# A change to a kernel

A Trainium2 kernel in raw Bass. Each change is traced through the code before it is run; then its result is given, and at the end why.

## The inputs

From the reference program:

~~~python
D_MODEL = 1024
BATCH = 1
SEQ = 1024
DEPTH = 1
DEC_BATCH = 8
DEC_SEQ = 1
PAST_LEN = 512
PAGE_SIZE = 128
HEAD_DIM = 64
DIL_GROUPS = ((128, 1), (512, 4), (2048, 16))
HEADS_PER_GROUP = 4
N_ATTN_HEADS = HEADS_PER_GROUP * len(DIL_GROUPS)
ATTN_W = N_ATTN_HEADS * HEAD_DIM
ATTN_OUT_W = HEADS_PER_GROUP * HEAD_DIM
STRIDE_STEPS = 128
CHUNK = 128
SG_GROUPS = 4
SG_GROUP_W = 128
SG_W = SG_GROUPS * SG_GROUP_W
D_FF = -(-8 * D_MODEL // (3 * 256)) * 256
IN_W = 3 * ATTN_W + 2 * SG_W + 2 * D_MODEL
EPS = 1e-6
SCALE = HEAD_DIM ** -0.5
NEG = -1e30
kernel_name = 'gated_dilated_attn_gmlp_decoder_step'
_drawn_inputs = setup_inputs
def setup_inputs(seed: int = 0) -> dict:
    key = jax.random.key(seed)
    ks = jax.random.split(key, 24)
    f32 = jnp.float32
    def nrm(k, shape, scale):
        return jax.random.normal(k, shape, f32) * scale
    def gain(k, shape):
        return 1.0 + 0.05 * jax.random.normal(k, shape, f32)
    cache_len = [min(w, PAST_LEN) for (w, _) in DIL_GROUPS]
    return {
        'x_prompt': nrm(ks[0], (BATCH, SEQ, D_MODEL), 1.0),
        'x_sample': nrm(ks[1], (DEC_BATCH, DEC_SEQ, D_MODEL), 1.0),
        'cache_win0': nrm(ks[2], (DEPTH, DEC_BATCH, cache_len[0], 2, HEADS_PER_GROUP, HEAD_DIM), 1.0),
        'cache_win1': nrm(ks[3], (DEPTH, DEC_BATCH, cache_len[1], 2, HEADS_PER_GROUP, HEAD_DIM), 1.0),
        'cache_win2': nrm(ks[4], (DEPTH, DEC_BATCH, cache_len[2], 2, HEADS_PER_GROUP, HEAD_DIM), 1.0),
        'g_mix_pre': gain(ks[5], (DEPTH, D_MODEL)),
        'g_mix_post': gain(ks[6], (DEPTH, D_MODEL)),
        'g_ffn_pre': gain(ks[7], (DEPTH, D_MODEL)),
        'g_ffn_post': gain(ks[8], (DEPTH, D_MODEL)),
        'w_in': nrm(ks[9], (DEPTH, D_MODEL, IN_W), D_MODEL ** -0.5),
        'ln_v_g': gain(ks[10], (DEPTH, SG_W)),
        'ln_v_b': nrm(ks[11], (DEPTH, SG_W), 0.02),
        'w_sg': nrm(ks[12], (DEPTH, SG_GROUPS, CHUNK, CHUNK), 0.5 * CHUNK ** -0.5),
        'b_sg': 1.0 + nrm(ks[13], (DEPTH, SG_GROUPS, CHUNK), 0.1),
        'w_proj_attn': nrm(ks[14], (DEPTH, ATTN_OUT_W, D_MODEL), ATTN_OUT_W ** -0.5),
        'w_proj_sg': nrm(ks[15], (DEPTH, SG_W, D_MODEL), SG_W ** -0.5),
        'w_out': nrm(ks[16], (DEPTH, D_MODEL, D_MODEL), D_MODEL ** -0.5),
        'w_gate': nrm(ks[17], (DEPTH, D_MODEL, D_FF), D_MODEL ** -0.5),
        'w_up': nrm(ks[18], (DEPTH, D_MODEL, D_FF), D_MODEL ** -0.5),
        'w_down': nrm(ks[19], (DEPTH, D_FF, D_MODEL), D_FF ** -0.5),
    }
def setup_inputs(seed=0):
    import zlib
    import numpy as np
    out = dict(_drawn_inputs(seed))
    spreads = {}
    factors = {'ln_v_b': 2.759}
    for name, (base, spread) in spreads.items():
        noise = np.random.default_rng([zlib.crc32(name.encode()), seed]).standard_normal(out[name].shape)
        drawn = base * np.exp(spread * noise) if base else spread * noise
        out[name] = __import__('jax').numpy.asarray(drawn.astype(out[name].dtype))
    for name, factor in factors.items():
        out[name] = (out[name] * factor).astype(out[name].dtype)
    return out
~~~

## The kernel

This version passes the check below. Parts that the changes do not touch are left out, as marked.

~~~python
from contextlib import ExitStack
import concourse.bass as bass
from concourse import mybir
ALU = mybir.AluOpType
ACT = mybir.ActivationFunctionType
F32 = mybir.dt.float32
F32R = mybir.dt.float32r
BF16 = mybir.dt.bfloat16
I32 = mybir.dt.int32
P = 128
D = 1024
KD = D // P
SEQ = 1024
NS = 8
NT = SEQ + NS
TG = NT // 3
HD = 64
SLOTS = 4
GROUPS = 3
AW = 768
# ... lines 21 to 27 left out
CKEYS = (128, 128, 32)
# ... lines 29 to 40 left out
FG = 4
# ... lines 42 to 50 left out
        self.eng, self.sem, self.n, self.term = eng, sem, 0, 0
# ... lines 52 to 63 left out
def build(nc, A, O):
    ctx = ExitStack()
    sem = lambda name: ctx.enter_context(nc.semaphore(name))
    base = (nc.sbuf_base + 31) // 32 * 32
    RB = KD * NT * 4
    R = [base + RB * i for i in range(5)]
    W = base + 5 * RB
    R4 = base + 4 * RB
    X = R4 + RB
    W = nc.sbuf_usable_end // 32 * 32 - 6 * 4096
    XEND = W
    def at(name, shape, dt, off):
        n = 4 if dt in (F32, F32R, I32) else 2
        for s in shape[1:]:
            n *= s
        assert off + n <= nc.sbuf_usable_end, (name, off, n)
        return nc.alloc_sbuf_tensor_at(name, shape, dt, offset=off), off + (n + 31) // 32 * 32
    with ctx:
# ... lines 82 to 84 left out
        h_hi, _ = at("h_hi", [P, KD, NT], F32R, R[0])
        h_lo, _ = at("h_lo", [P, KD, NT], F32R, R[1])
        xT, _ = at("xT", [P, KD, NT], F32, R[0])
        oa_hi, _o = at("oa_hi", [P, 2, NT], F32R, R[1])
        oa_lo, _o = at("oa_lo", [P, 2, NT], F32R, _o)
        pt, _o = at("pt", [P, 4, TG], F32, _o)
        f_hi, _ = at("f_hi", [P, KD, NT], F32R, R[1])
        mb, _ = at("mb", [P, KD, NT], F32, R[2])
        m_hi, _ = at("m_hi", [P, KD, NT], F32R, R[2])
        f_lo, _ = at("f_lo", [P, KD, NT], F32R, R[2])
        uv, _ = at("uv", [P, 8, NT], F32, R[3])
        ob_hi, _o = at("ob_hi", [P, 4, NT], F32R, R[3])
        ob_lo, _ = at("ob_lo", [P, 4, NT], F32R, _o)
        m_lo, _ = at("m_lo", [P, KD, NT], F32R, R[3])
        y2, _ = at("y2", [P, KD, NT], F32, R[3])
        g_pre, _o = at("g_pre", [P, D], F32, R[2])
        lnvg, _o = at("lnvg", [P, SGW], F32, _o)
        lnvb, _o = at("lnvb", [P, SGW], F32, _o)
        bsg, _o = at("bsg", [P, 4, P], F32, _o)
        wsg, _o = at("wsg", [P, 4, P], F32, _o)
        wsT, _o = at("wsT", [P, 4, P], F32, _o)
        vc, _o = at("vc", [P, 4, P], F32, _o)
        vt, _o = at("vt", [P, SGW], F32, _o)
        mixt, _o = at("mixt", [P, 4, P], F32, _o)
        w00, _o = at("w00", [NS, 8], F32, _o)
        vw, _o = at("vw", [NS, SGW], F32, _o)
        iot, _o = at("iot", [P, 256], I32, _o)
        iom, _o = at("iom", [P, 256], I32, _o)
        gpack, _o = at("gpack", [24, P], F32, _o)
        assert _o <= R[3]
        oaT, _o = at("oaT", [P, 2, NT], F32, R[3])
        pr, _o = at("pr", [P, 2, 1152], F32, _o)
        prT, _o = at("prT", [P, 9, P], F32, _o)
        qst, _o = at("qst", [P, 2, 2, GROUPS, P], F32, _o)
        otok, _o = at("otok", [P, 2, P], F32, _o)
        gt, _o = at("gt", [P, 2, TG], F32, _o)
        m_now, _o = at("m_now", [P, 4, P], BF16, _o)
        assert _o <= R[4]
        cv, _o = at("cv", [P, 24, 256], F32, R[3] + 2 * NT * 4)
        assert _o <= R[4]
        qk, _o = at("qk", [P, 6, NT], F32, R4)
        vtok, _o = at("vtok", [P, 25, P], F32, _o)
        kst, _ = at("kst", [P, 16, P], F32, _o)
        vT, VTO = at("vT", [P, GROUPS, NT], F32, _o)
        ga, _ = at("ga", [P, KD, NT], F32, R4)
        y1, _ = at("y1", [P, KD, NT], F32, R4)
        a_hi, _o = at("a_hi", [P, FG, NT], F32R, R4)
        a_lo, _ = at("a_lo", [P, FG, NT], F32R, _o)
        xin = [at(f"xin{i}", [P, D], F32, R4 + 4096 * i)[0] for i in range(8)]
        xins, _ = at("xins", [P, D], F32, X)
        m_main, _o = at("m_main", [P, 7, P], BF16, VTO)
        m_edge, _o = at("m_edge", [P, 32, 7], BF16, _o)
        m_far, _o = at("m_far", [P, 2, 256], BF16, _o)
        e_now, _o = at("e_now", [P, 32, 4], BF16, _o)
        ident, _o = at("ident", [P, P], F32, _o)
        ones, _o = at("ones", [P, P], F32, _o)
        gains, _o = at("gains", [P, 3, KD], F32, _o)
# ... lines 142 to 149 stand in the diff
        spT, _o = at("spT", [P, 6, 32], F32, _o)
# ... lines 151 to 156 stand in the diff
        xres, _ = at("xres", [P, D], F32, X)
        acc, _o = at("acc", [P, 3, TG], F32, X + 6 * TG * 4)
        diag, _o = at("diag", [P, 3, P], F32, _o)
        sq, _o = at("sq", [P, 2, TG], F32, _o)
        assert _o <= VTO, (_o, VTO)
        diag2, _ = at("diag2", [P, 3, P], F32, VTO)
        r2, _ = at("r2", [P, 3, TG], F32, X + 6 * TG * 4)
        yt, _ = at("yt", [P, 8, D], F32, R4)
        yts, _ = at("yts", [NS, D], F32, X)
        bank = [nc.alloc_psum_tensor(f"bank{i}", [P, 512], F32) for i in range(3)]
        psA = nc.alloc_psum_tensor("psA", [P, 512], F32)
        psB = nc.alloc_psum_tensor("psB", [P, 512], F32)
        psC = nc.alloc_psum_tensor("psC", [P, 512], F32)
        psT = [nc.alloc_psum_tensor(f"psT{i}", [P, 512], F32) for i in range(2)]
# ... lines 171 to 178 stand in the diff
        free = [sem(f"bank_free{i}") for i in range(3)]
        dve_s, act_s, pool_s = sem("dve_step"), sem("act_step"), sem("pool_step")
        x_in = [sem(f"x_landed{i}") for i in range(9)]
        gpre_in, small_in, gains_in = sem("g_pre_landed"), sem("small_landed"), sem("gains_landed")
        ident_s, masks_s, gains_t, gains_s = sem("ident_done"), sem("masks_done"), sem("gains_turned"), sem("gains_done")
        x_sq, x_v, x_sd, x_g, x_h, x_t, x_hi, x_lo = [sem("x_" + s) for s in (
            "squared", "var", "sd", "gained", "scaled", "turned", "hi", "lo")]
        uv_s = sem("uv_copied")
        tril_s, ws_t, ws_c = sem("w_sg_masked"), sem("w_sg_turned"), sem("w_sg_copied")
        ln_u, ln_v, ln_t, ln_var, ln_sd, ln_n, ln_mix, ln_o, ln_hi, ln_lo, ln_w, ln_wt = [sem("ln_" + s) for s in (
            "gelu_u", "gelu_v", "turned", "var", "sd", "normalised", "mixed", "gated", "hi", "lo", "weighted", "wturned")]
        sgv_out = sem("sg_v_stored")
        kv_t, kv_d = sem("kv_turned"), sem("kv_stored")
        kv_c = [sem("kv_copied_act"), sem("kv_copied_dve")]
# ... lines 193 to 202 stand in the diff
        xr_in = [sem(f"x_again{i}") for i in range(9)]
        xr_t = sem("x_again_turned")
        xr_c = [sem("x_again_copied_act"), sem("x_again_copied_dve")]
        y1_s, y1_q, y1_a = sem("y1_copied"), sem("y1_squared"), sem("y1_summed")
        n_s, n_v, n_sd, n_d, n_b = [[sem(f"norm{i}_{name}") for i in range(3)] for name in ("sum", "var", "sd", "diag", "spread")]
        r2_s = sem("norm1_copied")
        iota_s, far_s = sem("iota_done"), sem("m_far_started")
        x1_t, x1_s, x1_q, x1_a = sem("x1_term"), sem("x1_done"), sem("x1_squared"), sem("x1_summed")
        f_t, f_h, f_l = sem("f_scaled"), sem("f_hi"), sem("f_lo")
        ff_sg, ff_h, ff_l = sem("ff_silu"), sem("ff_hi"), sem("ff_lo")
        y2_q, y2_a = sem("y2_squared"), sem("y2_sq_summed")
        z_t, z_turn, z_out = sem("z_term"), sem("z_turned"), sem("z_stored")
        z_s = [sem("z_done_dve"), sem("z_done_pool")]
        z_c = [sem("z_copied_act"), sem("z_copied_dve")]
        block = ctx.enter_context(nc.Block())
        tgc = [slice(TG * t, TG * t + TG) for t in range(3)]
        NOFF = (0, P, TG - P)
# ... lines 220 to 223 left out
        def _(sp):
            w_in = A["w_in"][0]
            def load_w(u, par, src, kc):
                if not isinstance(u, int) or u >= 2:
                    sp.wait_ge(w_lo_s, u - 1)
                sp.dma_start(w_raw[par][:].rearrange("p (k c) -> p k c", k=kc), src).then_inc(w_in_s[par], 16)
            xp = A["x_prompt"][0].rearrange("(t p) d -> t p d", p=P)
            xs = A["x_sample"].rearrange("b s d -> (b s) d")
            for t in range(8):
                sp.dma_start(xin[t][:], xp[t]).then_inc(x_in[t], 16)
                if t == 0:
                    sp.dma_start(g_pre[:], A["g_mix_pre"][0:1, :].broadcast_to([P, D])).then_inc(gpre_in, 16)
                if t in (2, 3):
                    load_w(t - 2, t - 2, chunks(w_in, 0, 8, U_COL + P * (t - 2), P), 8)
            sp.dma_start(xins[0:NS, :], xs).then_inc(x_in[8], 16)
            for j, n in enumerate(("g_mix_post", "g_ffn_pre", "g_ffn_post")):
                sp.dma_start(gpack[8 * j:8 * j + 8, :], A[n][0].rearrange("(k p) -> k p", p=P)).then_inc(gains_in, 16)
            sp.dma_start(lnvg[:], A["ln_v_g"][0:1, :].broadcast_to([P, SGW])).then_inc(small_in, 16)
            sp.dma_start(lnvb[:], A["ln_v_b"][0:1, :].broadcast_to([P, SGW])).then_inc(small_in, 16)
            sp.dma_start(bsg[:].rearrange("p g t -> p (g t)"),
                         A["b_sg"].rearrange("l g t -> l (g t)").broadcast_to([P, SGW])).then_inc(small_in, 16)
            sp.dma_start(wsg[:], A["w_sg"][0].rearrange("g t s -> t g s")).then_inc(small_in, 16)
# ... lines 246 to 257 left out
            def store_kv(pair):
                sp.wait_ge(kv_c[0], 6 * (pair + 1))
                sp.wait_ge(kv_c[1], 5 * (pair + 1))
                for g, name in enumerate(("kv_prompt_g0", "kv_prompt_g1", "kv_prompt_g2")):
                    for kv in range(2):
                        dst = O[name][0, 0, :, kv, 2 * pair:2 * pair + 2, :].rearrange("s h d -> s (h d)")
                        src = vtok if kv else kst
                        for half in ((0, 1) if g == 2 else (1,)):
                            for r in range(4):
                                if kv:
# ... lines 268 to 270 left out
                                if g == 0:
                                    sp.dma_start(dst[r:P:4, :], src[96:128, tile, :]).then_inc(kv_d, 16)
                                else:
                                    first = 512 * half if g == 2 else 0
                                    sp.dma_start(dst[first + r:first + 512:4, :], src[:, tile, :]).then_inc(kv_d, 16)
            load_qkv(0)
            for i in range(4):
                u = U0["pb"] + i
                load_w(u, u % 2, chunks(A["w_proj_sg"][0], 0, 4, 256 * i, 256), 4)
                if i == 1:
                    sp.wait_ge(ln_n, 9)
                    sp.dma_start(O["sg_v_sample"][0, :, 0, :], vt[0:NS, :]).then_inc(sgv_out, 16)
# ... lines 283 to 285 left out
                load_w(u, u % 2, chunks(w_in, 0, 8, GB_COL + P * i, P), 8)
            load_qkv(1)
            for i in range(4):
                u = U0["gb1"] + i
                load_w(u, u % 2, chunks(w_in, 0, 8, GB_COL + P * (4 + i), P), 8)
                if i == 1:
# ... lines 292 to 302 stand in the diff
                load_w(u, u % 2, chunks(w_in, 0, 8, GA_COL + P * i, P), 8)
                if i == 1:
# ... lines 305 to 316 stand in the diff
            for i in range(2):
                u = U0["pa"] + i
                load_w(u, u % 2, chunks(A["w_proj_attn"][0], 0, 2, 512 * i, 512), 2)
            def x_again(t):
                rows, dst = (P, xre[t]) if t < 8 else (NS, xres)
                sp.dma_start(dst[0:rows, :], xp[t] if t < 8 else xs).then_inc(xr_in[t], 16)
            for i in range(8):
                u = U0["wo"] + i
                load_w(u, u % 2, chunks(A["w_out"][0], 0, 8, P * i, P), 8)
                if i == 1:
                    sp.wait_ge(m_l, 24)
# ... lines 328 to 331 left out
            with sp.Fori(0, ROUNDS) as i:
# ... lines 333 to 346 left out
            for q, t in enumerate(Z_ORDER):
                sp.wait_ge(z_c[0], min(2 * q + 2, q + 6))
                if q >= 5:
                    sp.wait_ge(z_c[1], q - 4)
                dst, src = (yp[t], yt[:, t, :]) if t < 8 else (O["y_sample"].rearrange("b s d -> (b s) d"), yts[:])
                sp.dma_start(dst, src).then_inc(z_out, 16)
            sp.wait_ge(z_out, 144)
            sp.wait_ge(kv_d, 16 * 64)
            sp.wait_ge(s_out, 48)
            sp.wait_ge(sgv_out, 16)
        @block.tensor
        def _(pe):
            mm = nc.tensor.matmul
            def turn(out, in_):
                k = in_.shape[0]
                return nc.tensor.transpose(out, in_, ident[0:k, 0:k])
# ... lines 363 to 366 left out
            def job(m, par, b, tg, kc, width, hi, lo, out=None, wait=True, aside=None):
                if wait:
                    pe.wait_ge(free[tg], m + 1)
# ... lines 370 to 385 left out
            def pair(U, M, hi, lo, after_pair, before=None, aside={}):
                for n in range(6):
# ... lines 388 to 392 left out
                    if n >= 3:
                        pe.wait_ge(free[(n - 3) // 2], M + (n - 3) % 2 + 2)
                    elif after_pair:
                        pe.wait_ge(free[(n + 3) // 2], M - 2 + (n + 3) % 2 + 2)
                    else:
                        pe.wait_ge(free[n], M + 1)
                    job(M + j, (U + j) % 2, 0, tg, 8, P, hi, lo, bank[n % 3], wait=False, aside=aside.get(n))
            def after_pair(M):
                return lambda tg: pe.wait_ge(free[(3 + tg) // 2], M + (3 + tg) % 2 + 2)
# ... lines 402 to 406 left out
            def first_pair(tg):
                for j in range(2):
# ... lines 409 to 412 left out
                    if n >= 3:
                        pe.wait_ge(free[(n - 3) // 2], (n - 3) % 2 + 2)
                    job(j, j, 0, tg, 8, P, h_hi, h_lo, bank[n % 3], wait=False)
            for t in range(9):
                src, rows = (xin[t], P) if t < 8 else (xins, NS)
# ... lines 418 to 427 left out
            turn(psC[:, 0:24], gpack[:, :]).then_inc(gains_t, 1)
            pe.wait_ge(tril_s, 4)
            for g in range(4):
                ins = turn(psT[0][:, P * g:P * g + P], wsg[:, g, :])
            ins.then_inc(ws_t, 1)
            for tg in range(3):
                pe.wait_ge(free[tg], 3)
# ... lines 435 to 437 left out
            def kv_turns(pair):
                for tg in range(3):
                    pe.wait_ge(free[tg], M0[f"qkv{pair}"] + 10)
                n = 0
                tiles = []
                for g in range(GROUPS):
                    tiles += [vT[:, g, 512 * hh + r:512 * hh + 512:4] for hh in range(2) for r in range(4)]
                    if g == 0:
                        tiles.append(vT[:, 0, 384:512])
                lots = [tiles[4 * a:4 * a + 4] for a in range(7)]
                keys = [qk[:, 3 + g, 256 * r + 128:256 * r + 256] for g in range(2) for r in range(4)]
# ... lines 449 to 459 stand in the diff
                pe.wait_ge(ln_v, c + 1)
                if c == 0:
                    pe.wait_ge(ws_c, 1)
                for g in range(4):
                    ins = turn(psT[0][0:n, P * g:P * g + P], vc[:, g, 0:n])
                ins.then_inc(ln_t, 1)
            def ln_mixing(c):
                if c == 0:
                    pe.wait_ge(ws_c, 1)
                if c < 8:
                    pe.wait_ge(ln_n, c + 1)
                    if c:
                        pe.wait_ge(ln_o, c)
                    for g in range(4):
                        ins = mm(psA[:, P * g:P * g + P], vt[:, P * g:P * g + P], wsT[:, g, :], start=True, stop=True)
                else:
                    pe.wait_ge(ln_w, 1)
                    pe.wait_ge(ln_o, 8)
                    for g in range(4):
                        ins = turn(psA[:, P * g:P * g + NS], vw[:, P * g:P * g + P])
# ... lines 480 to 493 left out
            def attention(pair, U, M):
                def scores(i, n):
                    r, hh, e = 2 * i + n // 4, n // 2 % 2, n % 2
                    N, T = 16 * pair + 8 * i + n, 8 * pair + 4 * i + n // 2
# ... lines 498 to 524 left out
                def pv(i, n):
                    r, hh, e = 2 * i + n // 4, n // 2 % 2, n % 2
                    N = 16 * pair + 8 * i + n
# ... lines 528 to 540 left out
                def oturn(i, t):
# ... lines 542 to 544 left out
                    turn(psO[:, 384:512], otok[:, t % 2, :]).then_inc(at_ot, 1)
                def gates(i, n):
                    for c in gate_chunks(n):
                        q, k = c // KD, c % KD
                        if k == 0:
                            if q % 3 == 0:
                                pe.wait_ge(w_lo_s, U + 2 * i + q // 3 + 1)
                            pe.wait_ge(free[q % 3], M + 2 * i + q // 3 + 1)
                            pe.wait_ge(free[(q - 2) % 3], M + 2 * i + (q - 2) // 3 + 2)
# ... lines 554 to 557 left out
                pe.wait_ge(kv_c[0], 6 * (pair + 1))
                pe.wait_ge(kv_c[1], 5 * (pair + 1))
                pe.wait_ge(free[2], M + 1)
                with pe.Fori(0, 2) as i:
                    scores(i, 0)
                    gates(i, 0)
                    for n in range(1, 9):
                        if n < 8:
                            scores(i, n)
# ... lines 567 to 572 left out
                pe.wait_ge(at_oc, 8 * pair + 9)
                for tg in range(3):
                    pe.wait_ge(free[tg], M + 5)
            attention(0, U0["gb0"], M0["gb0"])
            for j in range(9):
                u = U0["qkv1"] + j
# ... lines 579 to 632 stand in the diff
                    for g in range(GROUPS):
                        ins = turn(psC[0:32, 288 + 8 * g:296 + 8 * g], sst[0:NS, 1, 32 * g:32 * g + 32])
                    ins.then_inc(s_rows, 1)
                elif j == 7 and tg == 0:
                    pe.wait_ge(s_pn, 1)
                    turn(psA[:, 0:32], ssr[:, 0:128])
                    turn(psA[:, 32:64], ssr[:, 128:256])
                    turn(psA[0:32, 64:96], ssr[:, 256:288])
                    for g in range(GROUPS):
                        ins = turn(psA[0:NS, 96 + 32 * g:128 + 32 * g], ssr[:, 288 + 8 * g:296 + 8 * g])
                    ins.then_inc(s_pt, 1)
                elif j == 7 and tg == 1:
                    pe.wait_ge(s_ptc, 3)
                    pe.wait_ge(sv_in, 16 * 24)
                    first = True
                    for g in range(GROUPS):
                        for p in range(2):
                            out = psB[:, 16 * p:16 * p + 16].rearrange("k (n e) -> k n e", e=2)
                            w = spT[0:NS, 3 + g, :].rearrange("k (n s) -> k n s", s=4)[:, :, 2 * p:2 * p + 2]
                            mm(out, svt[:, g, 1, P * p:P * p + P], w, start=first, stop=False, skip_group_check=True)
                            first = False
                    for kk in range(24):
                        n, g = kk // 3, kk % 3
                        ck = CKEYS[g]
                        for p in range(2):
                            ins = mm(psB[:, 16 * p + 2 * n:16 * p + 2 * n + 2], cv[0:ck, kk, P * p:P * p + P],
                                     spT[0:ck, g, 4 * n + 2 * p:4 * n + 2 * p + 2], start=False,
                                     stop=(kk == 23 and p == 1), skip_group_check=True)
                    ins.then_inc(s_pv, 1)
# ... lines 662 to 664 left out
            for j in range(2):
                u = U0["pa"] + j
                unit(u, M0["pa"] + 4 * j, u % 2, 2, oa_hi, oa_lo, before=lambda tg: pe.wait_ge(oa_s, tg + 1))
            def x_turn(t):
                src, rows = (xre[t], P) if t < 8 else (xres, NS)
# ... lines 670 to 676 left out
            for j in range(WT):
# ... lines 678 to 681 left out
                unit(u, M0["wo"] + j, u % 2, 8, m_hi, m_lo, after=after,
                     before=(lambda tg: pe.wait_ge(m_l, 21 + tg + 1)) if j == 0 else None)
# ... lines 684 to 714 left out
            def ffn_round(i):
                first = isinstance(i, int)
# ... lines 717 to 720 left out
                for j in range(2 if first else 0, 2 * FG):
                    unit(U0["ffn"] + 12 * i + j, M0["ffn"] + 16 * i + j, j % 2, 8, f_hi, f_lo,
                         before=after_pair(M0["ffn"]) if first and j == 2 else None)
                for j in range(4):
                    unit(U0["ffn"] + 12 * i + 8 + j, M0["ffn"] + 16 * i + 8 + 2 * j, j % 2, 4, a_hi, a_lo,
                         before=(lambda tg: pe.wait_ge(ff_l, 12 * i + 9 + tg + 3)) if j == 0 else None)
# ... lines 727 to 750 left out
            def z_turn_tile(q, ks=range(KD)):
                t = Z_ORDER[q]
                rows = P if t < 8 else NS
# ... lines 754 to 772 left out
        def by4(ps, n=P):
            return ps[:, :].rearrange("p (k n) -> p k n", k=4)[:, :, 0:n]
        @block.scalar
        def _(act):
            fn = nc.scalar.activation
            act.sem_inc(at_c0, 1)
            act.sem_inc(at_oc, 1)
            def split(u, par, m_used):
# ... lines 781 to 783 left out
                fn(w_hi[par][:], w_raw[par][:], ACT.Copy).then_inc(w_hi_s, 1)
            def split_in(u0, per, i, j, m_used):
                u = u0 + j + 2
                par = u % 2
                if isinstance(i, int):
                    u += per * i
                    if u < UNITS:
                        split(u, par, m_used)
                    return
                act.wait_ge(w_in_s[par], 16 * (u // 2 + 1) + 8 * per * i)
                act.wait_ge(full[2], m_used)
                fn(w_hi[par][:], w_raw[par][:], ACT.Copy).then_inc(w_hi_s, 1)
            def square(t):
                src, rows = (xin[t], P) if t < 8 else (xins, NS)
                act.wait_ge(x_in[t], 16)
                if t >= 6:
                    act.wait_ge(x_sq, t - 5)
                fn(uv[0:rows, 2 + t % 6, 0:D], src[0:rows, :], ACT.Square, accum_out=stat[0:rows, t:t + 1]).then_inc(x_sq, 1)
            def x_high(t):
                n = P if t < 8 else NS
# ... lines 804 to 811 stand in the diff
            for t in range(9):
                if 0 < t < 8:
                    square(t + 1)
                rows = P if t < 8 else NS
                act.wait_ge(x_v, t + 1)
                fn(stat[0:rows, 18 + t:19 + t], stat[0:rows, 9 + t:10 + t], ACT.Sqrt).then_inc(x_sd, 1)
                if t == 0:
                    square(1)
                if t:
                    x_high(t - 1)
                if t == 1:
                    split(0, 0, None)
                if t == 2:
                    split(1, 1, None)
# ... lines 826 to 838 stand in the diff
                        act.wait_ge(full[tg], 2 * i + j + 1)
                        fn(uv[:, 2 * i + j, tgc[tg]], bank[tg][:, 0:TG], ACT.Copy).then_inc(free[tg], 1)
                    split_in(0, 2, i, j, 2 * i + j + 1)
            def qkv_copy(pair, j, tg):
                act.wait_ge(full[tg], M0[f"qkv{pair}"] + j + 1)
                src = bank[tg][:, 0:TG]
                n = TG // 4 if tg < 2 else (SEQ - 2 * TG) // 4
                last = []
                if j < 6:
                    out = qk[:, j, 0:SEQ].rearrange("p (r i) -> p r i", r=4)[:, :, TG // 4 * tg:TG // 4 * tg + n]
                    a = fn(out, src[:, 0:4 * n].rearrange("p (i r) -> p r i", r=4), ACT.Copy)
                else:
                    a = fn(vT[:, j - 6, TG * tg:TG * tg + 4 * n], src[:, 0:4 * n], ACT.Copy)
                if tg == 2:
                    a.then_inc(act_s, 1)
                    a = fn(sqkv[:, pair, j, :], src[:, 4 * n:TG], ACT.Copy)
                    act.wait_ge(act_s, 9 * pair + j + 1)
                a.then_inc(free[tg], 1)
            def kv_copy(pair):
                for a in range(0, 11, 2):
# ... lines 859 to 865 stand in the diff
                if c:
                    act.wait_ge(ln_t, c)
                fn(vc[:, :, 0:n], uv[:, 4:8, cols], ACT.Gelu_apprx_tanh).then_inc(ln_v, 1)
                fn(uv[:, 0:4, cols], uv[:, 0:4, cols], ACT.Gelu_apprx_tanh).then_inc(ln_u, 1)
            for tg in range(3):
                act.wait_ge(free[tg], M0["qkv0"] + 1)
            gelus(0)
            for j in range(9):
                n = P if j < 8 else NS
                rows = n
                qkv_copy(0, j, 0)
                act.wait_ge(ln_var, j + 1)
                fn(stat[0:rows, 40:41], stat[0:rows, 39:40], ACT.Sqrt).then_inc(ln_sd, 1)
                qkv_copy(0, j, 1)
                qkv_copy(0, j, 2)
                act.wait_ge(ln_o, j + 1)
                fn(ob_hi[:, :, P * j:P * j + n], mixt[:, :, 0:n], ACT.Copy).then_inc(ln_hi, 1)
                if j < 8:
                    gelus(j + 1)
                split_in(U0["qkv0"], 0, 0, j, M0["qkv0"] + j + 1)
            kv_copy(0)
            act.wait_ge(sgv_out, 16)
            with act.Fori(0, 2) as i:
                for j in range(2):
                    for b in range(2):
                        for tg in range(3):
                            m = 4 * i + 2 * j + b
                            act.wait_ge(full[tg], M0["pb"] + m + 1)
                            fn(mb[:, m, tgc[tg]], bank[tg][:, 0:TG], ACT.Copy, scale=0.5).then_inc(free[tg], 1)
                    split_in(U0["pb"], 2, i, j, M0["pb"] + 4 * i + 2 * j + 2)
            def attention(pair, U, M):
# ... lines 897 to 901 left out
                def copy0(i, n):
                    N = 16 * pair + 8 * i + n
                    act.wait_ge(at_t0, N + 1)
                    act.wait_ge(at_pv, N + 1)
                    fn(prT[:, 0:4, :], by4(psT[0]), ACT.Copy).then_inc(at_c0, 1)
                def ocopy(i, t):
# ... lines 908 to 910 left out
                    fn(out[:, t % 2, bass.ds(2 * i + t // 2, 1), :].rearrange("p o i -> p (o i)"), psO[:, 384:512],
                       ACT.Copy).then_inc(at_oc, 1)
                def gate(i, q):
# ... lines 914 to 916 left out
                    fn(gt[:, q % 2, :], gbank[q % 2][:, 0:TG], ACT.Tanh, scale=0.5).then_inc(free[q % 3], 1)
# ... lines 918 to 1049 left out
            for q, t in enumerate(Z_ORDER):
                dst, rows = (yt[:, t, :], P) if t < 8 else (yts[:], NS)
                act.wait_ge(z_turn, q + 1)
                for a in range(2 if q < 5 else 1):
                    fn(dst[:, 512 * a:512 * a + 512], psZ[q][a][0:rows, :], ACT.Copy).then_inc(z_c[0], 1)
        @block.vector
        def _(dve):
            v = nc.vector
            st = Steps(dve, dve_s)
            for tg in range(3):
                dve.sem_inc(free[tg], 1)
# ... lines 1061 to 1081 left out
            for t in range(9):
                src, rows = (xin[t], P) if t < 8 else (xins, NS)
                dve.wait_ge(x_sq, t + 1)
                v.tensor_scalar(stat[0:rows, 9 + t:10 + t], stat[0:rows, t:t + 1], 1.0 / D, EPS, ALU.mult, ALU.add
                                ).then_inc(x_v, 1)
                dve.wait_ge(x_sd, t + 1)
                st.link(v.reciprocal(stat[0:rows, 27 + t:28 + t], stat[0:rows, 18 + t:19 + t]))
                dve.wait_ge(x_g, t + 1)
                v.tensor_scalar(src[0:rows, :], src[0:rows, :], stat[0:rows, 27 + t:28 + t], None, ALU.mult).then_inc(x_h, 1)
# ... lines 1091 to 1097 left out
            v.tensor_scalar(m_far[:, 1, :], iom[:], 0.0, NEG, ALU.is_gt, ALU.mult).then_inc(far_s, 1)
            with dve.Fori(0, 4) as i:
                for j in range(2):
                    lo_in(0, 2, i, j)
            def kv_copy(pair):
                if pair:
                    dve.wait_ge(kv_d, 16 * 32)
# ... lines 1105 to 1111 stand in the diff
                dve.wait_ge(ln_t, c + 1)
                st.link(v.bn_stats(stat[0:n, 30:36], psT[0][0:n, :]))
                st.link(v.bn_aggr(stat[0:n, 36:38], stat[0:n, 30:36]))
                v.tensor_scalar(stat[0:n, 39:40], stat[0:n, 37:38], EPS, None, ALU.add).then_inc(ln_var, 1)
                dve.wait_ge(ln_sd, c + 1)
# ... lines 1117 to 1119 left out
                st.link(v.tensor_scalar(vt[0:n, :], psT[0][0:n, :], stat[0:n, 36:37], stat[0:n, 41:42], ALU.subtract, ALU.mult))
                st.link(v.tensor_tensor(vt[0:n, :], vt[0:n, :], lnvg[0:n, :], ALU.mult))
                v.tensor_tensor(vt[0:n, :], vt[0:n, :], lnvb[0:n, :], ALU.add).then_inc(ln_n, 1)
                dve.wait_ge(ln_n, c + 1)
                if c == 8:
                    for g in range(4):
                        st.link(v.tensor_scalar(vw[:, P * g:P * g + P], vt[0:NS, P * g:P * g + P], w00[:, g:g + 1],
                                                w00[:, 4 + g:5 + g], ALU.mult, ALU.add))
# ... lines 1128 to 1131 left out
                if c < 8:
                    st.link(v.tensor_tensor(mixt[:], by4(psA), bsg[:], ALU.add))
                    v.tensor_tensor(mixt[:], mixt[:], uv[:, 0:4, cols], ALU.mult).then_inc(ln_o, 1)
                else:
                    v.tensor_tensor(mixt[:, :, 0:n], by4(psA, n), uv[:, 0:4, cols], ALU.mult).then_inc(ln_o, 1)
# ... lines 1137 to 1146 left out
            def attention(pair, U, M):
                def maxima(i, n):
                    r, hh = 2 * i + n // 4, n // 2 % 2
                    N, s_ = 16 * pair + 8 * i + n, n % 2
# ... lines 1151 to 1170 left out
                    v.tensor_scalar(stat[:, 48 + s_:49 + s_], mx[0], mx[1], -SCALE, ALU.max, ALU.mult).then_inc(at_m, 1)
# ... lines 1172 to 1180 left out
                def gated(i, q):
                    G = 12 * pair + 6 * i + q
                    part = mb[:, bass.ds(4 * pair + 2 * i + q // 3, 1), tgc[q % 3]].rearrange("p o t -> p (o t)")
                    dve.wait_ge(free[q % 3], M + 2 * i + q // 3 + 2)
                    v.scalar_tensor_tensor(part, gt[:, q % 2, :], 1.0, part, ALU.add, ALU.mult).then_inc(at_gu, 1)
                    if q % 3 == 2:
                        lo_in(U, 2, i, q // 3)
                def outputs(i, n):
                    N, T = 16 * pair + 8 * i + n, 8 * pair + 4 * i + n // 2
# ... lines 1190 to 1214 left out
            st.link(v.memset(qz[:], 0.0))
            for p in range(2):
                for e in range(2):
                    hd = slice(HD * e, HD * e + HD)
                    st.link(v.tensor_copy(qz[hd, p, :, :, e], sqkv[hd, p, 0:3, :]))
            dve.sem_inc(s_qz, 1)
# ... lines 1221 to 1241 stand in the diff
                    st.link(v.tensor_copy(ssr[:, 0:288], psC[0:32, 0:288]))
                    st.link(v.tensor_tensor(ssr[:, 288:312], psC[0:32, 288:312], smask[:].rearrange("p g n -> p (g n)"), ALU.add))
                    st.link(v.reduce_max(stat[0:32, 55:56], ssr[:, 0:312], mybir.AxisListType.X))
                    v.tensor_scalar(stat[0:32, 53:54], stat[0:32, 55:56], -SCALE, None, ALU.mult).then_inc(s_ssr, 1)
                    dve.wait_ge(s_exp, 1)
                    st.link(v.reciprocal(stat[0:32, 56:57], stat[0:32, 54:55]))
                    v.tensor_scalar(ssr[:, 0:312], ssr[:, 0:312], stat[0:32, 56:57], None, ALU.mult).then_inc(s_pn, 1)
                if j == 7:
                    dve.wait_ge(s_pt, 1)
                    v.tensor_copy(spT[:, 0:2, :].rearrange("p g n -> p (g n)"), psA[:, 0:64]).then_inc(s_ptc, 1)
                    v.tensor_copy(spT[0:32, 2, :], psA[0:32, 64:96]).then_inc(s_ptc, 1)
                    v.tensor_copy(spT[0:NS, 3:6, :].rearrange("p g n -> p (g n)"), psA[0:NS, 96:192]).then_inc(s_ptc, 1)
                lo_in(U0["ga"], 0, 0, j)
            dve.wait_ge(s_pv, 1)
            for e in range(2):
                hd = slice(HD * e, HD * e + HD)
                v.tensor_copy(oaT[hd, :, SEQ:NT], psB[hd, 0:32].rearrange("d (p n e) -> d p n e", p=2, e=2)[:, :, :, e]
                              ).then_inc(s_oa, 1)
            for tg in range(3):
# ... lines 1261 to 1275 stand in the diff
                n = P if t < 8 else NS
                dve.wait_ge(xr_t, t + 1)
                v.tensor_copy(xT[:, 4:8, P * t:P * t + n], by4(psT[1], n)).then_inc(xr_c[1], 1)
            dve.wait_ge(gains_s, 1)
            for j in range(WT):
                for tg in range(3):
# ... lines 1282 to 1286 left out
            def head(phase, tg):
                ps = (psT[0] if phase == 0 else psC)[:, 0:3]
                var = cols[phase][0]
                dve.wait_ge(n_s[phase], tg + 1)
                if phase == 2:
                    st.link(v.tensor_tensor(var, ps, r2c[tg], ALU.mult))
                    st.link(v.tensor_tensor(var, var, r2c[tg], ALU.mult))
                    ps = var
                v.tensor_scalar(var, ps, 1.0 / D, EPS, ALU.mult, ALU.add).then_inc(n_v[phase], 1)
            def tail(phase, tg):
# ... lines 1297 to 1300 left out
                elif phase == 2:
# ... lines 1302 to 1308 left out
            def apply(tg, at_step={}):
                dve.wait_ge(n_b[0], tg + 1)
                for m in range(KD + 2):
                    k = 8 * tg + m
                    if m < KD:
                        if k >= 3:
                            dve.wait_ge(x1_a, k - 2)
                        v.scalar_tensor_tensor(nt_[:, k % 3, :], y1[:, m, tgc[tg]], gains[:, 0, m:m + 1],
                                               psR[tg % 2][:, 0:TG], ALU.mult, ALU.mult).then_inc(x1_t, 1)
                    if m in at_step:
                        at_step[m]()
                    if m >= 2:
# ... lines 1321 to 1324 left out
                        else:
                            dve.wait_ge(x1_a, k)
                            v.tensor_tensor(acc[:, tg, :], acc[:, tg, :], nt_[:, k % 3, :], ALU.add).then_inc(x1_a, 1)
# ... lines 1328 to 1366 left out
            def ffn_round(i):
                first = isinstance(i, int)
# ... lines 1369 to 1420 left out
            for q in range(5, 9):
                t = Z_ORDER[q]
                dst, rows = (yt[:, t, :], P) if t < 8 else (yts[:], NS)
# ... lines 1424 to 1426 left out
        def _(pool):
# ... lines 1428 to 1434 left out
            for t in range(9):
                src, rows = (xin[t], P) if t < 8 else (xins, NS)
# ... lines 1437 to 1457 left out
            def queries(pair):
# ... lines 1459 to 1555 left out
def kernel(**inputs):
# ... lines 1557 to 1565 left out
    for name, shape in _OUTS:
        O[name] = nc.dram_tensor(f"out_{name}", shape, F32, kind="ExternalOutput").ap()
# ... lines 1568 to 1570 left out
~~~

## The check

Each version is built for the chip and then run in the instruction-level simulator with its race detector on. The run must end, and the outputs must be finite and agree with the reference within bounds. A version can fail by a data race, a semaphore race, a deadlock, NaN or inf, wrong values, a read of memory that it has not written, or a refusal by the build. The simulator fills memory that was never written with NaN and refuses most reads of bytes that still belong to an earlier tile. The race detector takes semaphore waits and drains, with what follows from them, as order. Queue order serves between TensorE's matmuls and transposes, except in the row-tile case below; on another engine it does not order a compute instruction's write after an earlier compute instruction's read, whatever the distance. It also counts as data races, when nothing orders them, two engines on one PSUM bank and 32-partition quadrant, reads included; two matmuls from different row tiles of one tiling mode into one bank and quadrant; and two Pool instructions in which different Q7 cores both read or both write the same 16 partitions, the cores being counted from each operand's start partition. A wait on an engine's compute instruction covers its earlier compute instructions. Most reads of SBUF or PSUM bytes last written under another tensor's name are refused, padding included.

## Change 1, to the kernel above

~~~diff
--- before.py
+++ after.py
@@ -142,8 +142,9 @@
         sqkv, _o = at("sqkv", [P, 2, 9, NS], F32, _o)
         stat, _o = at("stat", [P, 64], F32, _o)
         assert _o <= XEND, (_o, XEND)
-        kraw, _o = at("kraw", [P, 4, 256], F32, X)
-        kcT, _o = at("kcT", [P, 2, 256], F32, _o)
+        kraw, _o = at("kraw", [P, 2, 256], F32, X)
+        qb, _o = at("qb", [P, 2, 256], F32, _o)
+        kq, _o = at("kq", [P, 2, 256], F32, _o)
         qz, _o = at("qz", [P, 2, 3, NS, 2], F32, _o)
         sst, _o = at("sst", [P, 2, 96], F32, _o)
         ssr, _o = at("ssr", [32, 320], F32, _o)
@@ -151,6 +152,7 @@
         smask, _o = at("smask", [32, 3, NS], F32, _o)
         svt, _o = at("svt", [NS, 3, 2, 256], F32, _o)
         assert _o <= VTO, (_o, VTO)
+        qtok, _ = at("qtok", [NS, GROUPS, 256], F32, VTO)
         nt_, _o = at("nt_", [P, 3, TG], F32, X)
         sg, _ = at("sg", [P, NT], F32, _o)
         xre = [at(f"xre{i}", [P, D], F32, R[1] + 4096 * i)[0] for i in range(8)]
@@ -171,8 +173,10 @@
         psR = [psA, psB]
         Z_ORDER = (3, 4, 0, 1, 2, 5, 6, 7, 8)
         psZ = [psT, bank[0:2], psT, bank[0:2], psT, bank[0:2], [bank[2], psB], [psC, psT[0]], [psT[1], psA]]
+        psK = psT + psR
         psX = [psT, psR]
         gbank, psO = bank[0:2], bank[2]
+        q_rows = nc.dram_tensor("q_rows", (NS, AW), F32).ap()
         w_in_s = [sem(f"w_landed{i}") for i in range(2)]
         w_hi_s, w_lo_s = sem("w_hi_done"), sem("w_lo_done")
         full = [sem(f"bank_full{i}") for i in range(3)]
@@ -193,10 +197,11 @@
         at_q, at_s, at_m, at_p, at_t0, at_t1, at_c0, at_c1, at_pv, at_o, at_ot, at_oc, at_g, at_gu = [sem("at_" + s) for s in (
             "query", "scores", "max", "probs", "turned0", "turned1", "copied0", "copied1", "pv", "otok", "oturned",
             "ocopied", "tanh", "gated")]
-        sk_in = [sem(f"k_cache_landed{i}") for i in range(4)]
+        q_out = sem("s_query_stored")
+        sk_in, sq_in = [[sem(f"{name}{i}") for i in range(2)] for name in ("k_cache_landed", "s_query_landed")]
         sv_in = sem("v_cache_landed")
-        s_qz, s_kt, s_kc, s_sc, s_self, s_sst, s_rows, s_ssr, s_exp, s_pn, s_pt, s_ptc, s_pv, s_oa, s_nt, s_nc, s_out = [
-            sem("s_" + s) for s in ("queries", "k_turned", "k_copied", "scores", "self", "scores_out", "rows", "rows_out",
+        s_qz, s_kq, s_sc, s_self, s_sst, s_rows, s_ssr, s_exp, s_pn, s_pt, s_ptc, s_pv, s_oa, s_nt, s_nc, s_out = [
+            sem("s_" + s) for s in ("queries", "k_times_q", "scores", "self", "scores_out", "rows", "rows_out",
                                     "exp", "probs", "probs_turned", "probs_out", "pv", "o_out", "new_turned", "new_out",
                                     "new_stored")]
         oa_h, oa_s, m_t, m_h, m_l, ga_s = sem("oa_hi"), sem("oa_lo"), sem("m_sum"), sem("m_hi"), sem("m_lo"), sem("ga_tanh")
@@ -292,11 +297,12 @@
                     store_kv(1)
             def load_k(kk):
                 n, g = kk // 3, kk % 3
-                ck, first = CKEYS[g], 0
+                ck = CKEYS[g]
                 rows = A[f"cache_win{g}"][0, n].rearrange("(s r) k h d -> s r k (h d)", r=DIL[g])[:, 0]
-                if kk >= 4:
-                    sp.wait_ge(s_kt, kk - 3)
-                sp.dma_start(kraw[0:ck, kk % 4, :], rows[:, 0, :]).then_inc(sk_in[kk % 4], 16)
+                if kk >= 2:
+                    sp.wait_ge(s_kq, kk - 1)
+                sp.dma_start(kraw[0:ck, kk % 2, :], rows[:, 0, :]).then_inc(sk_in[kk % 2], 16)
+                sp.dma_start(qb[0:ck, kk % 2, :], q_rows[n:n + 1, 256 * g:256 * g + 256].broadcast_to([ck, 256])).then_inc(sq_in[kk % 2], 16)
                 sp.dma_start(cv[0:ck, kk, :], rows[:, 1, :]).then_inc(sv_in, 16)
             for i in range(8):
                 u = U0["ga"] + i
@@ -305,12 +311,12 @@
                     sp.wait_ge(at_oc, 17)
                     sp.wait_ge(at_gu, 26)
                     sp.wait_ge(kv_d, 16 * 64)
-                    for kk in range(8):
+                    sp.wait_ge(s_nc, 5)
+                    sp.dma_start(q_rows, qtok[:].rearrange("b g c -> b (g c)")).then_inc(q_out, 16)
+                    sp.wait_ge(q_out, 16)
+                if 1 <= i < 7:
+                    for kk in range(4 * i - 4, 4 * i):
                         load_k(kk)
-                elif 1 < i < 6:
-                    for kk in range(4 * i, 4 * i + 4):
-                        load_k(kk)
-            sp.wait_ge(s_nc, 3)
             for g in range(GROUPS):
                 sp.dma_start(O[f"kv_sample_g{g}"][0, :, 0].rearrange("b k h d -> b (k h d)"),
                              svt[:, g].rearrange("b k c -> b (k c)")).then_inc(s_out, 16)
@@ -449,11 +455,10 @@
                 keys += [qk[:, 5, 256 * r + 128 * hh:256 * r + 128 * hh + 128] for hh in range(2) for r in range(4)]
                 lots += [keys[4 * a:4 * a + 4] for a in range(4)]
                 for a, lot in enumerate(lots):
-                    before = (6 if a % 2 == 0 else 5) * pair + a // 2
-                    if before:
-                        pe.wait_ge(kv_c[a % 2], before)
+                    if a >= 4:
+                        pe.wait_ge(kv_c[a % 2], (6 if a % 2 == 0 else 5) * pair + a // 2 - 1)
                     for b, src in enumerate(lot):
-                        ins = turn(psT[a % 2][:, P * b:P * b + P], src)
+                        ins = turn(psK[a % 4][:, P * b:P * b + P], src)
                     ins.then_inc(kv_t, 1)
             def ln_turn(c):
                 n = P if c < 8 else NS
@@ -579,54 +584,27 @@
                 unit(u, M0["qkv1"] + j, u % 2, 8, h_hi, h_lo)
             kv_turns(1)
             attention(1, U0["gb1"], M0["gb1"])
-            def k_turn(kk):
-                ck = CKEYS[kk % 3]
-                pe.wait_ge(sk_in[kk % 4], 16 * (kk // 4 + 1))
-                if kk >= 2:
-                    pe.wait_ge(s_kc, kk - 1)
-                for p in range(2):
-                    ins = turn(psT[kk % 2][:, ck * p:ck * p + ck], kraw[0:ck, kk % 4, P * p:P * p + P])
-                ins.then_inc(s_kt, 1)
-            def k_scores(kk):
-                n, g = kk // 3, kk % 3
-                ck = CKEYS[g]
-                pe.wait_ge(s_kc, kk + 1)
-                if kk == 0:
-                    pe.wait_ge(s_qz, 1)
-                for p in range(2):
-                    c = 32 * g + 4 * n + 2 * p
-                    ins = mm(psA[0:ck, c:c + 2], kcT[:, kk % 2, ck * p:ck * p + ck], qz[:, p, g, n, :], start=True, stop=True)
-                ins.then_inc(s_sc, 1)
             def sample_step(j, tg):
                 if j == 0 and tg == 0:
                     for g in range(GROUPS):
-                        for kv in range(2):
-                            for p in range(2):
+                        for p in range(2):
+                            for kv in range(2):
                                 c = 256 * kv + P * p
-                                ins = turn([psA, psB, psC][g][0:NS, c:c + P], sqkv[:, p, 3 + 3 * kv + g, :])
+                                turn([psA, psB, psC][g][0:NS, c:c + P], sqkv[:, p, 3 + 3 * kv + g, :])
+                            c = 256 * (g % 2) + P * p
+                            ins = turn(psT[g // 2][0:NS, c:c + P], sqkv[:, p, g, :])
                     ins.then_inc(s_nt, 1)
-                if j < 6:
-                    if tg == 0:
-                        k_turn(4 * j)
-                        k_turn(4 * j + 1)
-                    elif tg == 1:
-                        if j == 0:
-                            pe.wait_ge(s_nc, 3)
-                        k_scores(4 * j)
-                        k_scores(4 * j + 1)
-                        k_turn(4 * j + 2)
-                        k_turn(4 * j + 3)
-                    else:
-                        k_scores(4 * j + 2)
-                        k_scores(4 * j + 3)
                 elif j == 6 and tg == 0:
+                    pe.wait_ge(s_nc, 5)
+                    pe.wait_ge(s_qz, 1)
                     for g in range(GROUPS):
                         for p in range(2):
                             out = psB[0:NS, 32 * g:32 * g + 32].rearrange("k (n s) -> k n s", s=4)[:, :, 2 * p:2 * p + 2]
                             ins = mm(out, sqkv[:, p, 3 + g, :], qz[:, p, g], start=True, stop=True)
                     ins.then_inc(s_self, 1)
                 elif j == 6 and tg == 1:
-                    pe.wait_ge(s_sst, 3)
+                    pe.wait_ge(s_sst, 1)
+                    pe.wait_ge(s_sc, 24)
                     turn(psC[0:32, 0:128], sst[:, 0, 0:32])
                     turn(psC[0:32, 128:256], sst[:, 0, 32:64])
                     turn(psC[0:32, 256:288], sst[0:32, 0, 64:96])
@@ -804,8 +782,8 @@
                 act.wait_ge(x_t, t + 1)
                 for a in range(2):
                     fn(h_hi[:, 4 * a:4 * a + 4, P * t:P * t + n], by4(psX[t % 2][a], n), ACT.Copy).then_inc(x_hi, 1)
-            def first_copies(tg):
-                for j in range(2):
+            def first_copies(tg, js=(0, 1)):
+                for j in js:
                     act.wait_ge(full[tg], j + 1)
                     fn(uv[:, j, tgc[tg]], bank[(2 * tg + j) % 3][:, 0:TG], ACT.Copy).then_inc(free[tg], 1)
             square(0)
@@ -826,13 +804,14 @@
                 if t in (5, 8):
                     first_copies(t // 3 - 1)
             x_high(8)
+            first_copies(2, [0])
+            split_in(0, 2, 0, 0, 1)
+            first_copies(2, [1])
+            split_in(0, 2, 0, 1, 2)
             act.wait_ge(gains_t, 1)
             fn(gains[:, :, :].rearrange("p a k -> p (a k)"), psC[:, 0:24], ACT.Copy).then_inc(gains_s, 1)
             act.wait_ge(ws_t, 1)
             fn(wsT[:, :, :].rearrange("p g t -> p (g t)"), psT[0][:, :], ACT.Copy).then_inc(ws_c, 1)
-            first_copies(2)
-            split_in(0, 2, 0, 0, 1)
-            split_in(0, 2, 0, 1, 2)
             with act.Fori(1, 4) as i:
                 for j in range(2):
                     for tg in range(3):
@@ -859,7 +838,7 @@
                     act.wait_ge(kv_t, 11 * pair + a + 1)
                     n = 1 if a == 6 else 4
                     out = vtok[:, 4 * a:4 * a + n] if a < 7 else kst[:, 4 * (a - 7):4 * (a - 7) + 4]
-                    fn(out, by4(psT[0])[:, 0:n], ACT.Copy).then_inc(kv_c[0], 1)
+                    fn(out, by4(psK[a % 4])[:, 0:n], ACT.Copy).then_inc(kv_c[0], 1)
             def gelus(c):
                 n = P if c < 8 else NS
                 cols = slice(P * c, P * c + n)
@@ -1105,7 +1084,7 @@
                 for a in range(1, 11, 2):
                     dve.wait_ge(kv_t, 11 * pair + a + 1)
                     out = vtok[:, 4 * a:4 * a + 4] if a < 7 else kst[:, 4 * (a - 7):4 * (a - 7) + 4]
-                    v.tensor_copy(out, by4(psT[1])).then_inc(kv_c[1], 1)
+                    v.tensor_copy(out, by4(psK[a % 4])).then_inc(kv_c[1], 1)
             dve.wait_ge(small_in, 96)
             for c in range(9):
                 n = P if c < 8 else NS
@@ -1221,21 +1200,26 @@
             dve.wait_ge(s_nt, 1)
             for g in range(GROUPS):
                 v.tensor_copy(svt[:, g].rearrange("b k c -> b (k c)"), [psA, psB, psC][g][0:NS, :]).then_inc(s_nc, 1)
-            def k_copy(kk):
-                ck = CKEYS[kk % 3]
-                dve.wait_ge(s_kt, kk + 1)
+            v.tensor_copy(qtok[:, 0:2, :].rearrange("b g c -> b (g c)"), psT[0][0:NS, :]).then_inc(s_nc, 1)
+            v.tensor_copy(qtok[:, 2, :], psT[1][0:NS, 0:256]).then_inc(s_nc, 1)
+            def k_scores(kk):
+                n, g = kk // 3, kk % 3
+                ck = CKEYS[g]
+                dve.wait_ge(sk_in[kk % 2], 16 * (kk // 2 + 1))
+                dve.wait_ge(sq_in[kk % 2], 16 * (kk // 2 + 1))
                 if kk >= 2:
                     dve.wait_ge(s_sc, kk - 1)
-                v.tensor_copy(kcT[:, kk % 2, 0:2 * ck], psT[kk % 2][:, 0:2 * ck]).then_inc(s_kc, 1)
+                v.tensor_tensor(kq[0:ck, kk % 2, :], kraw[0:ck, kk % 2, :], qb[0:ck, kk % 2, :], ALU.mult).then_inc(s_kq, 1)
+                dve.wait_ge(s_kq, kk + 1)
+                v.tensor_reduce(sst[0:ck, 0, 32 * g + 4 * n:32 * g + 4 * n + 4],
+                                kq[0:ck, kk % 2, :].rearrange("p (s d) -> p s d", d=HD), mybir.AxisListType.X, ALU.add
+                                ).then_inc(s_sc, 1)
             for j in range(8):
                 if j < 6:
                     for kk in range(4 * j, 4 * j + 4):
-                        k_copy(kk)
+                        k_scores(kk)
                 if j == 6:
-                    dve.wait_ge(s_sc, 24)
                     dve.wait_ge(s_self, 1)
-                    v.tensor_copy(sst[:, 0, 0:64], psA[:, 0:64]).then_inc(s_sst, 1)
-                    v.tensor_copy(sst[0:32, 0, 64:96], psA[0:32, 64:96]).then_inc(s_sst, 1)
                     v.tensor_copy(sst[0:NS, 1, :], psB[0:NS, 0:96]).then_inc(s_sst, 1)
                     dve.wait_ge(s_rows, 1)
                     dve.wait_ge(masks_s, 2)
@@ -1261,15 +1245,21 @@
                 dve.wait_ge(oa_h, tg + 1)
                 v.tensor_tensor(oa_lo[:, :, tgc[tg]], oaT[:, :, tgc[tg]], oa_hi[:, :, tgc[tg]].bitcast(F32), ALU.subtract
                                 ).then_inc(oa_s, 1)
-            for k in range(24):
+            def merge_product(k):
                 m, tg = k // 3, k % 3
-                a, b = pt[:, 2 * (k % 2), :], pt[:, 2 * (k % 2) + 1, :]
                 dve.wait_ge(full[tg], M0["pa"] + m + 1)
                 if k >= 2:
                     dve.wait_ge(m_l, k - 1)
-                v.scalar_tensor_tensor(a, ga[:, m, tgc[tg]], 1.0, bank[tg][:, 0:TG], ALU.add, ALU.mult).then_inc(free[tg], 1)
+                v.scalar_tensor_tensor(pt[:, 2 * (k % 2), :], ga[:, m, tgc[tg]], 1.0, bank[tg][:, 0:TG], ALU.add, ALU.mult
+                                       ).then_inc(free[tg], 1)
+            merge_product(0)
+            for k in range(24):
+                m, tg = k // 3, k % 3
+                if k < 23:
+                    merge_product(k + 1)
                 dve.wait_ge(free[tg], M0["pa"] + m + 2)
-                v.scalar_tensor_tensor(b, a, 0.5, mb[:, m, tgc[tg]], ALU.mult, ALU.add).then_inc(m_t, 1)
+                v.scalar_tensor_tensor(pt[:, 2 * (k % 2) + 1, :], pt[:, 2 * (k % 2), :], 0.5, mb[:, m, tgc[tg]], ALU.mult, ALU.add
+                                       ).then_inc(m_t, 1)
                 if k % 12 == 11:
                     lo_in(U0["pa"], 0, 0, k // 12)
             def x_copy(t):
~~~

### Trace

1. The diff in order.
- Layout: `kraw` becomes two slots; `qb` and `kq` replace its other half and `kcT`; `qtok` lies at `VTO`.
- `psK = psT + psR`; DRAM tensor `q_rows`; semaphores `q_out`, `sk_in`/`sq_in` (two each), `s_kq`.
- SP: `load_k` adds a query broadcast; loads run over i = 1..6; the query is stored first.
- PE: `kv_turns` rotates over four banks; `k_turn` and `k_scores` go; query turns enter psT; `s_nc` and `s_qz` waits move to j == 6.
- ACT: `first_copies(2)` is split and moved up; `kv_copy` reads `psK[a % 4]`.
- DVE: `kv_copy` likewise; two `qtok` copies; `k_scores` by multiply and reduce; `merge_product` runs one step ahead.

2. Bytes. The old pair took 4096 + 2048 = 6144; the new three take 3 x 2048 = 6144, so `qz` and later names keep their offsets. `qtok` is 3072 bytes at `VTO`, over `m_main` (1792), `m_edge` (448) and 832 of `m_far`. Could a mask still be read? DVE writes `qtok` after `s_nt`, which PE raises after `attention(1, ...)`, so the mask reads are covered. `diag2` takes the place later, after DVE has passed waits that follow `q_out`.

3. Query path. g=0: psT[0] columns 0..255; g=1: 256..511; g=2: psT[1] 0..255. The two copies read exactly these and fill all 768 columns of `qtok`. `s_nc` reaches 3 + 2 = 5. SP waits for 5, stores `q_rows`, waits `q_out` at 16, then loads rows, so the DRAM read follows the landed write, as the Trainium skill's DMA page requires. Head s = 2p + e sits at 64s in both K and query, and the reduction writes column 32g + 4n + s, the old c + e.

4. `load_k` slots. kk=0,1: no wait. kk=2: `s_kq` >= 1, product 0 finished with both its inputs. kk=12: >= 11. kk=23: >= 22. Each DVE wait is 16 * (kk // 2 + 1): 16, 112 and 192. Load kk starts only after DVE has waited for kk-2 and used it, so two fills never share a count in flight. `kq`: product kk waits `s_sc` >= kk-1, reduction kk-2; reduction kk waits `s_kq` >= kk+1. The race closes both ways. `kq` ends over old `kst`/`vT` bytes; DVE's first `sk_in` wait follows SP's `kv_d` wait, and PE's reads precede `s_nt`.

5. Does SP block a weight DVE needs? i=1: loads 0..3 need DVE j=0, which starts with them; weights ga and ga+1 are already issued. DVE then needs ga+2, loaded at the head of i=2 before load 4. i=3: ga+3 waits `w_lo_s` for ga+1, done in attention. i=6 issues loads 20..23 for j=5, and its weight waits for ga+4's low part, made at j=2. No cycle.

6. Sample scores on PE. At j=6 `s_nc` >= 5 protects psB, and `s_qz` precedes the qz read. The psC turns wait `s_sst` >= 1 and `s_sc` >= 24; rows 0:128, 0:128 and 0:32 of `sst[:, 0]` are all written by reductions. DVE needs no PE event for scores 20..23, so this ends.

7. `merge_product`. Product 0 runs before the loop; trip k=0 runs product 1, then sum 0. Trip 11 runs product 12, waiting `m_l` >= 11, the result of item 10, already issued. Trip 22 runs product 23 with `m_l` >= 22. Slot 2 * (k % 2) was last read by sum k-2, older than that wait. Closed.

8. `first_copies(2)` moved before `gains_t`. The visible PE tail after the gains turn issues only turns, then waits free >= 3, so the last first-pair jobs precede it. `split_in` j=0 asks full[2] >= 1, unit 0's use. Nothing between reuses psC or psT[0]. Fine.

9. `kv_turns` reuse. a=4: `kv_c[0]` >= 6*pair + 1, lot 0's copy. a=5: `kv_c[1]` >= 5*pair + 1, lot 1. a=10: 6*pair + 4, lot 6. Correct at distance four. Lots 0..3 have no wait, so who used psT, psA and psB before? For pair 1 it is attention(0), whose end waits `at_oc` >= 9, behind the score readers and probability copies.

10. Pair 0: who last used psA? `ln_mixing(8)` turns `vw` into psA (`ins = turn(psA[:, P * g:P * g + NS], ...)`) and DVE reads it: `v.tensor_tensor(mixt[:, :, 0:n], by4(psA, n), uv[...], ALU.mult).then_inc(ln_o, 1)`, raising `ln_o` to 9. Is that mixing before `kv_turns(0)`? ACT reaches `kv_copy(0)` only after `act.wait_ge(ln_o, 9)` at j=8, and `kv_turns(0)` at a=4 waits for `kv_c[0]` >= 1. Mixing placed after it would hang, so it comes first.

11. Does anything hold lot 2's write to psA until that read ends? The entry waits are free[tg] >= M0["qkv0"] + 10. ACT gives the last of these at `qkv_copy(0, 8, 2)`, before it waits `ln_o` 9; from DVE they carry only `ln_var` 9. `ln_mixing(8)` waits `ln_w` 1 and `ln_o` 8, which covers psT[0] but not the new psA read. Lots 0 and 1 wait for nothing, nor does lot 2. The first `kv_c` wait is at a=4, after lot 2's four turns into psA. The old version kept lots in psT, where this read did not matter.

12. The call site is left out, so an unseen `ln_o` or `ln_lo` wait before `kv_turns(0)` cannot be excluded; no printed line supplies one. PE writing and DVE reading psA is both a write-after-read race and a bank conflict by the Trainium skill's PSUM page. Eight turns into psT separate them, which is time and not order.

13. Weighing: the decode query path, loads and merge pipeline close. The unguarded psA write in pair 0 is the fault met first, so the forecast is a data race, with the unseen call site as the remaining doubt.

Verdict before the run: it fails with a data race (chance of passing: 35 in 100).

### Result

The version failed with a data race.

~~~text
PsumBankConflict: PSUM bank conflict (core 0): DVE READ(psA) and the earlier PE WRITE(psA) both use PSUM bank 3, partitions 0-31, and nothing orders them: the earlier instruction is PE instruction #1385 and engine DVE is only synchronized with PE instructions through #1373.
Prior Instruction I-1829 :  PE Matmult out=[dt.float32@psA_set+384:[[512, 128], [1, 128]]] in=[dt.float32@ident_113_set:[[128, 128], [1, 128]], dt.float32@vT_95_set+1034:[[3096, 128], [4, 128]]] start_tensor_calc=True stop_tensor_calc=True is_transpose=True tile_size=(128, 128) tile_position=(0, 0)  update:S[kv_turned]++1
Current Instruction I-10145 : DVE TensorTensor wait:S[ln_gelu_u]>=9 out=[dt.float32@mixt_78_set:[[512, 128], [128, 4], [1, 8]]] in=[dt.float32@psA_set:[[512, 128], [128, 4], [1, 8]], dt.float32@uv_65_set+1024:[[8256, 128], [1032, 4], [1, 8]]] op=AluOpType.mult  update:S[ln_gated]++1
~~~

## Why change 1 failed

Another version passed the same check. Against the failing version:

~~~diff
--- before.py
+++ after.py
@@ -455,6 +455,8 @@
                 keys += [qk[:, 5, 256 * r + 128 * hh:256 * r + 128 * hh + 128] for hh in range(2) for r in range(4)]
                 lots += [keys[4 * a:4 * a + 4] for a in range(4)]
                 for a, lot in enumerate(lots):
+                    if a == 2 and pair == 0:
+                        pe.wait_ge(ln_o, 9)
                     if a >= 4:
                         pe.wait_ge(kv_c[a % 2], (6 if a % 2 == 0 else 5) * pair + a // 2 - 1)
                     for b, src in enumerate(lot):
~~~

`kv_turns` now writes each lot to `psK[a % 4]`, with `psK = psT + psR` and `psR = [psA, psB]`, so lot 2 goes to psA. In pair 0 the last user of psA is chunk 8 of the gating. `ln_mixing(8)` turns `vw` into psA, and DVE reads it in `v.tensor_tensor(mixt[:, :, 0:n], by4(psA, n), ...)`, which raises `ln_o` to 9.

The first `kv_c` wait stands at `a >= 4`. The entry waits on `free` come from ACT copies made before ACT waits for that `ln_o`, so no printed wait holds lot 2 behind the read.

The PE instruction named reads `vT` at element 1034 = 1032 + 2, which is g = 1, r = 2, tile 11. That is lot 2's fourth turn, into `psA+384`, and it carries `kv_turned`. #1385 minus #1373 is 12, which fits three lots of four turns.

Before the change the lots used only psT, and attention's use of psA came after `kv_c` waits that follow ACT's `ln_o` 9.

The added `pe.wait_ge(ln_o, 9)` at `a == 2` orders lots 2 and 3 after the read, which is a cure. The rule is in the message and the check. The Trainium skill's PSUM page says that overlapping accesses raise `PSUM_COLLISION` and spoil reads. A late read would also find psA overwritten, so a chip is exposed (not run).

The trace in hindsight. The forecast was right. Step 11 decided it: `free` carries only `ln_var` 9, and lot 2 meets no wait before its four turns into psA. Step 10 had found the reader and shown that the mixing must come before `kv_turns(0)`. 

The call site was left out. Step 12 kept open an unseen `ln_o` or `ln_lo` wait there, and the message settles that no such order existed. Step 8's order of the first-pair jobs also rested partly on left-out lines. The repaired version passes with everything else unchanged, so the simulator accepts the query round trip, the two-slot loads, the moved `first_copies(2)` and `merge_product`.

To carry over. When a rotation of PSUM banks is widened to banks that another phase uses, find each new bank's last reader before the first lap, and name the wait that orders the first write after it. The waits that guard reuse inside the rotation start only on the second lap.
